# A change to a kernel

A Trainium2 kernel in Tile for eight cores. Each change is traced through the code before it is run; then its result is given, and at the end why.

## The inputs

From the reference program:

~~~python
D_MODEL = 2048
BATCH = 1
SEQ = 256
DEPTH = 2
CHUNK = 64
EPS = 1e-6
A_BLOCK = 128
A_GROUPS = 4
A_WIDTH = D_MODEL // 2
A_GROUP_DIM = A_WIDTH // A_GROUPS
B_WINDOWS = (2, 4, 8, 16)
B_GROUPS = len(B_WINDOWS)
B_WIDTH = D_MODEL // 2
B_GROUP_DIM = B_WIDTH // B_GROUPS
EVEN_IN = 2 * A_WIDTH + B_WIDTH
EVEN_MIX = A_WIDTH + B_WIDTH
C_HEADS = 16
C_HEAD_DIM = 128
C_WIDTH = C_HEADS * C_HEAD_DIM
Q_BLOCK = 128
ODD_IN = 3 * C_WIDTH + C_HEADS
D_FF = 5632
CONV_WIDTH = 3
N_EVEN = (DEPTH + 1) // 2
N_ODD = DEPTH // 2
kernel_name = 'hybrid_gmlp_pool_fox_encoder'
_drawn_inputs = setup_float32
def setup_float32(seed: int = 0) -> dict:
    key = jax.random.key(0)
    ks = jax.random.split(key, 20)
    f32 = jnp.float32
    def nrm(k, shape, scale):
        return jax.random.normal(k, shape, f32) * scale
    return {
        'x': nrm(ks[0], (BATCH, SEQ, D_MODEL), 1.0),
        'norm_mix_g': 1.0 + nrm(ks[1], (DEPTH, D_MODEL), 0.05),
        'norm_ffn_g': 1.0 + nrm(ks[2], (DEPTH, D_MODEL), 0.05),
        'final_norm_g': 1.0 + nrm(ks[3], (D_MODEL,), 0.05),
        'w_in_even': nrm(ks[4], (N_EVEN, D_MODEL, EVEN_IN), D_MODEL ** -0.5),
        'ln_v_g': 1.0 + nrm(ks[5], (N_EVEN, A_GROUPS, A_GROUP_DIM), 0.05),
        'ln_v_b': nrm(ks[6], (N_EVEN, A_GROUPS, A_GROUP_DIM), 0.02),
        'w_spatial': nrm(ks[7], (N_EVEN, A_GROUPS, A_BLOCK, A_BLOCK), A_BLOCK ** -0.5),
        'b_spatial': 1.0 + nrm(ks[8], (N_EVEN, A_GROUPS, A_BLOCK), 0.1),
        'w_pool': nrm(ks[9], (N_EVEN, B_GROUPS, B_GROUP_DIM, B_GROUP_DIM), B_GROUP_DIM ** -0.5),
        'pool_scale': 1.0 + nrm(ks[10], (N_EVEN, B_WIDTH), 0.1),
        'w_out_even': nrm(ks[11], (N_EVEN, EVEN_MIX, D_MODEL), EVEN_MIX ** -0.5),
        'w_in_odd': nrm(ks[12], (N_ODD, D_MODEL, ODD_IN), D_MODEL ** -0.5),
        'b_forget': jax.random.uniform(ks[13], (N_ODD, C_HEADS), f32, 1.0, 5.0),
        'w_out_odd': nrm(ks[14], (N_ODD, C_WIDTH, D_MODEL), C_WIDTH ** -0.5),
        'w_up': nrm(ks[15], (DEPTH, D_MODEL, 2 * D_FF), D_MODEL ** -0.5),
        'conv_w': nrm(ks[16], (DEPTH, CONV_WIDTH, 2 * D_FF), CONV_WIDTH ** -0.5),
        'conv_b': nrm(ks[17], (DEPTH, 2 * D_FF), 0.02),
        'w_down': nrm(ks[18], (DEPTH, D_FF, D_MODEL), D_FF ** -0.5),
    }
def setup_float32(seed=0):
    import zlib
    import numpy as np
    out = dict(_drawn_inputs(seed))
    spreads = {}
    factors = {'ln_v_g': 3.074, 'ln_v_b': 7.312, 'conv_b': 3.409}
    for name, (base, spread) in spreads.items():
        noise = np.random.default_rng([zlib.crc32(name.encode()), seed]).standard_normal(out[name].shape)
        drawn = base * np.exp(spread * noise) if base else spread * noise
        out[name] = __import__('jax').numpy.asarray(drawn.astype(out[name].dtype))
    for name, factor in factors.items():
        out[name] = (out[name] * factor).astype(out[name].dtype)
    return out
def setup_inputs():
    return {k: jnp.asarray(v).astype(jnp.bfloat16) for k, v in setup_float32(0).items()}
~~~

## The kernel

This version passes the check below.

~~~python
import numpy as np
import ml_dtypes
from concourse import mybir
import concourse.bass as bass
bf = mybir.dt.bfloat16
f32 = mybir.dt.float32
AF = mybir.ActivationFunctionType
ALU = mybir.AluOpType
AX = mybir.AxisListType
ET = mybir.EngineType
GROUPS = [list(range(8))]
D, KB, T = 2048, 16, 128
FF, FC = 5632, 704
EPS = 1e-6
WINDOWS = (2, 4, 8, 16)
def input_shard_spec():
    ab = ("core_a", "core_b")
    al = ("core_a", "core_b", "hbm")
    return {
        "w_spatial": (None, ab, None, None),
        "b_spatial": (None, ab, None),
        "ln_v_g": (None, ab, None),
        "ln_v_b": (None, ab, None),
        "w_pool": (None, ab, None, None),
        "pool_scale": (None, ab),
        "w_out_odd": (None, al, None),
        "w_down": (None, al, None),
    }
def _tables():
    b16 = ml_dtypes.bfloat16
    k = np.arange(128)
    ident = np.eye(128)
    neg_u = -(k[:, None] <= k[None, :]).astype(np.float64)
    neg_1 = -np.ones((128, 128))
    mask = np.where(k[None, :] > k[:, None], -1e30, 0.0)
    m32 = np.arange(32)
    sel = [((k[:, None] % 16 == m32[None, :] % 16) & (m32[None, :] // 16 == c)) for c in range(2)]
    oh = np.zeros((128, 4, 128))
    for n in range(4):
        for c in range(2):
            for j in range(4):
                oh[n * 8 + c * 4 + j, n, (k // 32 == j) & ((k % 32) // 16 == c)] = 1
    const = np.concatenate([neg_u, neg_1, mask], axis=1).astype(b16)
    sel = np.concatenate(sel, axis=1).astype(b16)
    oh = oh.reshape(128, 512)[0:32].astype(b16)
    e = ((k[:, None] % 16 == k[None, :] % 16) / D).astype(np.float32)
    tab = np.zeros((8, 128, 5, 128), b16)
    for core in range(8):
        if core % 2 == 0:
            tab[core, :, 0] = ident
            continue
        w = WINDOWS[core // 2]
        s, t = k[:, None], k[None, :]
        cnt = np.minimum(k + 1, w)
        inside = ((s <= t) & (s > t - w)).astype(np.float64)
        b0 = inside / cnt - ident
        hi = b0.astype(b16)
        tab[core, :, 1] = hi
        tab[core, :, 2] = b0 - hi.astype(np.float64)
        tab[core, :, 3] = inside / w - ident
        tab[core, :, 4] = (s - 128 > t - w) / w
    return ident.astype(b16), const, sel, oh, e, tab
def kernel(tc, ins, outs):
    from contextlib import ExitStack
    with ExitStack() as st:
        _body(tc, tc.nc, ins, outs[0], st)
def _sync_dep(tc, frm, to, why):
    tc.add_manual_dep(frm.ins, to.ins.name, mybir.DependencyInfo(mybir.DependencyClass.Sync, mybir.DependencyReason.DATA), reason=why)
class _Side:
    def __init__(self, gen):
        self.gen, self.ready, self.done, self.result = gen, 0.0, False, None
    def step(self, weave):
        try:
            cost, wait = next(self.gen)
            weave.t += cost
            self.ready = weave.t + wait
        except StopIteration as e:
            self.done, self.result = True, e.value
class _Weave:
    def __init__(self):
        self.t, self.sides = 0.0, []
    def start(self, gen):
        s = _Side(gen)
        s.step(self)
        self.sides.append(s)
        return s
    def tick(self, cost):
        self.t += cost
        for s in self.sides:
            while not s.done and s.ready <= self.t:
                s.step(self)
        self.sides = [s for s in self.sides if not s.done]
    def finish(self, side):
        while not side.done:
            self.t = max(self.t, side.ready)
            self.tick(0.0)
        return side.result
def _body(tc, nc, ins, out, st):
    pid = nc.sync.partition_id()
    gpid = nc.gpsimd.partition_id()
    ident_np, const_np, sel_np, oh_np, e_np, tab_np = _tables()
    sel_d = nc.inline_tensor(sel_np, name="tab_sel")
    oh_d = nc.inline_tensor(oh_np, name="tab_oh")
    ident_d = nc.inline_tensor(ident_np, name="tab_ident")
    const_d = nc.inline_tensor(const_np, name="tab_const")
    e_d = nc.inline_tensor(e_np, name="tab_e")
    tab_d = nc.inline_tensor(tab_np, name="tab_core")
    wp = st.enter_context(tc.sbuf_pool(name="weights", bufs=1))
    ap_ = st.enter_context(tc.sbuf_pool(name="acts", bufs=1))
    sc = st.enter_context(tc.sbuf_pool(name="scratch", bufs=2))
    ps_mm = st.enter_context(tc.psum_pool(name="ps_mm", bufs=4))
    ps_tr = st.enter_context(tc.psum_pool(name="ps_tr", bufs=3))
    ps_f = st.enter_context(tc.psum_pool(name="ps_f", bufs=1))
    def mm_tile():
        return ps_mm.tile([128, 512], f32, name="mm")
    def tr_tile():
        return ps_tr.tile([128, 4, 128], bf, name="tr")
    x = ins["x"]
    W = _Weave()
    big = []
    limit = [4000]
    def load(dst, src, kb, after=None):
        i = nc.sync.dma_start(out=dst, in_=src)
        acc = 0
        for j, k in reversed(big):
            acc += k
            if acc >= limit[0]:
                _sync_dep(tc, i, j, "load window")
                break
        if gate[0] is not None:
            _sync_dep(tc, i, gate[0], "load gate")
        big.append((i, kb))
        return i
    gate = [None]
    xin = [sc.tile([128, D], bf, name=f"xin{n}", tag="psum_out") for n in range(2)]
    idt = ap_.tile([128, 128], bf, name="idt")
    ident = idt[:]
    g0row = ap_.tile([16, 128], bf, name="g0row")
    nc.gpsimd.dma_start(out=idt[:], in_=ident_d[:, :])
    nc.scalar.dma_start(out=xin[0][:, 0:1024], in_=x[0, 0:128, 0:1024])
    nc.scalar.dma_start(out=xin[0][:, 1024:2048], in_=x[0, 0:128, 1024:2048])
    nc.scalar.dma_start(out=g0row[:], in_=ins["norm_mix_g"][0].rearrange("(k p) -> k p", p=128))
    nc.scalar.preload_act_table_set("gelu_and_others")
    wsr = ap_.tile([128, 128], bf, name="wsr")
    bsr = ap_.tile([128, 1], bf, name="bsr")
    craw = ap_.tile([8, 2, 704], bf, name="craw")
    for v in range(2):
        nc.gpsimd.dma_start(out=craw[0:6, v, :], in_=ins["conv_w"].rearrange("l j c -> j l c")[:, :, bass.ds(gpid * FC + v * FF, FC)])
        nc.gpsimd.dma_start(out=craw[6:8, v, :], in_=ins["conv_b"][:, bass.ds(gpid * FC + v * FF, FC)])
    grow = ap_.tile([32, 256], bf, name="grow")
    nc.gpsimd.dma_start(out=grow[0:16, :], in_=ins["norm_ffn_g"].rearrange("l (r f) -> (l r) f", f=256))
    nc.gpsimd.dma_start(out=grow[16:24, :], in_=ins["norm_mix_g"][1].rearrange("(r f) -> r f", f=256))
    nc.gpsimd.dma_start(out=grow[24:32, :], in_=ins["final_norm_g"].rearrange("(r f) -> r f", f=256))
    wie = ins["w_in_even"][0].rearrange("(k p) n -> p k n", p=128)
    lng = ap_.tile([128, 256], bf, name="lng")
    lnb = ap_.tile([128, 256], bf, name="lnb")
    win = {}
    for c, base in (("v", (pid // 2) * 256 + 1024), ("u", (pid // 2) * 256 + (pid % 2) * 2048)):
        win[c] = []
        for q in range(2):
            w = wp.tile([128, 8, 256], bf, name=f"win{c}{q}")
            load(w[:], wie[:, 8 * q:8 * q + 8, bass.ds(base, 256)], 512)
            win[c].append(w)
        if c == "v":
            load(wsr[:], ins["w_spatial"][0, 0], 32)
            load(lng[:], ins["ln_v_g"][0, 0].partition_broadcast(128), 64)
            load(lnb[:], ins["ln_v_b"][0, 0].partition_broadcast(128), 64)
    load(xin[1][:], x[0, 128:256, :], 512)
    with nc.allow_non_contiguous_dma(reason="128 biases"):
        load(bsr[:], ins["b_spatial"][0].rearrange("o p -> p o"), 16)
    tab = ap_.tile([128, 5, 128], bf, name="tab")
    load(tab[:], tab_d[bass.ds(pid, 1)].squeeze(0), 160)
    wpl = ap_.tile([128, 2, 256], bf, name="wpl")
    load(wpl[:], ins["w_pool"][0, 0].rearrange("(c p) o -> p c o", p=128), 128)
    pscr = ap_.tile([128, 256], bf, name="pscr")
    load(pscr[:], ins["pool_scale"][0].partition_broadcast(128), 64)
    xob = sc.tile([128, D], bf, name="xob", tag="ag", bufs=1)
    for n in range(2):
        load(xob[32 * n:32 * n + 16, :], x[0, bass.ds(pid * 16 + n * 128, 16), :], 64)
    selt = ap_.tile([128, 64], bf, name="selt")
    load(selt[:], sel_d[:, :], 32)
    sel = [selt[:, 0:32], selt[:, 32:64]]
    em = ap_.tile([128, 128], f32, name="em")
    load(em[:], e_d[:, :], 64)
    oht = ap_.tile([32, 512], bf, name="oht")
    load(oht[:], oh_d[:, :], 16)
    onehot = oht[:].rearrange("p (n m) -> p n m", n=4)
    wo_e = [wp.tile([128, D], bf, name=f"woe{i}") for i in range(2)]
    for i in range(2):
        load(wo_e[i][:], ins["w_out_even"][0][bass.ds((pid // 2) * 256 + (pid % 2) * 1024 + i * 128, 128), :], 512)
    ct = ap_.tile([128, const_np.shape[1]], bf, name="ct")
    neg_u1 = ct[:, 0:256]
    neg_u = ct[:, 0:128]
    cmask = ct[:, 256:384]
    bfr = ap_.tile([128, 2], bf, name="bfr")
    gn = ap_.tile([128, 4, 256], bf, name="gn")
    G_FFN0, G_FFN1, G_MIX1, G_FINAL = range(4)
    limit[0] = 900
    def load_up(l, ch, t):
        src = ins["w_up"][l].rearrange("(k p) n -> p k n", p=128)
        o, wd, nk = ((0, 256, 8), (256, 448, 4))[ch]
        t[ch] = [[], []]
        for q in range(16 // nk):
            for v in range(2):
                w = wp.tile([128, nk, wd], bf, name=f"up{ch}{v}_{q}")
                load(w[:], src[:, q * nk:q * nk + nk, bass.ds(pid * FC + v * FF + o, wd)], 128 * nk * wd * 2 // 1024)
                t[ch][v].append(w)
                yield
    def up_w(t, v, m, k, width=128):
        ch, o = (0, m * 128) if m < 2 else (1, (m - 2) * 128)
        nk = 8 if ch == 0 else 4
        return t[ch][v][k // nk][:, k % nk, o:o + width]
    def down_tile(l, i):
        alias = ["winv0", "winv1", "winu0", "winu1", "woe0", "woe1"]
        w = wp.tile([128, D], bf, name=f"dn{l}_{i}", tag=f"dn{i}" if l == 0 else alias[i])
        if i == 5:
            nc.vector.memset(w[0:64, 0:1024], 0.0)
            nc.vector.memset(w[0:64, 1024:2048], 0.0)
        return w
    pad = down_tile(0, 5)
    def load_down(l):
        tiles = []
        for i in range(6):
            w = pad if (l, i) == (0, 5) else down_tile(l, i)
            if i < 5:
                load(w[:], ins["w_down"][l, i * 128:i * 128 + 128, :], 512)
            else:
                load(w[64:128, :], ins["w_down"][l, 640:704, :], 256)
            tiles.append(w)
        return tiles
    def load_in_odd():
        src = ins["w_in_odd"][0].rearrange("(k p) n -> p k n", p=128)
        tiles = {}
        wf = wp.tile([128, KB, 2], bf, name="wiof")
        with nc.allow_non_contiguous_dma(reason="two forget columns"):
            load(wf[:], src[:, :, bass.ds(pid * 2 + 3 * 2048, 2)], 64)
        for s in (2, 0, 1):
            tiles[s] = []
            for q in range(2):
                w = wp.tile([128, 8, 256], bf, name=f"wio{s}_{q}")
                load(w[:], src[:, 8 * q:8 * q + 8, bass.ds(pid * 256 + s * 2048, 256)], 512)
                tiles[s].append(w)
        tiles['f'] = wf
        return tiles
    up, dn = {0: {}, 1: {}}, {}
    mhalf = ap_.tile([128, 1], f32, name="mhalf")
    nc.vector.memset(mhalf[:], -0.5)
    def rstd_of(dst, src, scale, eps=EPS):
        v = sc.tile([128, 1], f32, name="rs_v")
        nc.vector.tensor_scalar(v[:], src, scale, eps, ALU.mult, ALU.add)
        nc.gpsimd.tensor_tensor(dst, v[:], mhalf[:], ALU.pow)
    hts = {}
    def new_ht(n):
        h = sc.tile([128, KB, T + 2], bf, name="ht", bufs=3)
        if n == 0:
            nc.vector.memset(h[:, :, 0:2], 0.0)
        else:
            nc.vector.tensor_copy(h[:, :, 0:2], hts[0][:, :, T:T + 2])
        hts[n] = h
        return h
    xres = [ap_.tile([128, 256], f32, name=f"xres{n}") for n in range(2)]
    wst = ap_.tile([128, 128], bf, name="wst")
    bs = ap_.tile([128, 1], f32, name="bs")
    wps = ap_.tile([128, 2, 256], bf, name="wps")
    bfg = ap_.tile([128, 2], f32, name="bfg")
    cc = ap_.tile([128, 11, 8], f32, name="cc")
    gt0 = ap_.tile([128, KB], f32, name="gt0")
    def setup_even():
        t1 = tr_tile()
        nc.tensor.transpose(t1[:, 0, :], wsr[:], ident)
        nc.vector.tensor_copy(wst[:], t1[:, 0, :])
        nc.vector.memset(wst[64:128, 0:64], 0.0)
        nc.vector.tensor_copy(bs[:], bsr[:])
    def setup_wps():
        nc.vector.tensor_tensor(wps[:], wpl[:], pscr[:].unsqueeze(1).to_broadcast([128, 2, 256]), ALU.mult)
    def setup_late():
        for i in range(0, 4, 2):
            m = mm_tile()
            for a in range(2):
                nc.tensor.matmul(m[:, a * 256:a * 256 + 256], onehot[0:32, i + a, :], grow[:], start=True, stop=True)
            nc.vector.tensor_copy(gn[:, i:i + 2, :].rearrange("p a b -> p (a b)"), m[:])
        m = mm_tile()
        for n in range(2):
            for c in range(2):
                for j in range(4):
                    o = c * 1024 + j * 256
                    nc.tensor.matmul(m[32 * j:32 * j + 32, n * 256:n * 256 + 256], sel[c][32 * n:32 * n + 16, :], xob[32 * n:32 * n + 16, o:o + 256], start=c == 0, stop=c == 1, tile_position=(32 * n, 32 * j), skip_group_check=True)
            nc.vector.tensor_copy(xres[n][:], m[:, n * 256:n * 256 + 256])
    def setup_conv():
        t2 = tr_tile()
        t2v = t2[:].rearrange("p a b -> p (a b)")
        for m in range(5):
            nc.tensor.transpose(t2v[:, 16 * m:16 * m + 8], craw[:, 0, m * 128:m * 128 + 128], ident[0:8, 0:8])
            nc.tensor.transpose(t2v[:, 16 * m + 8:16 * m + 16], craw[:, 1, m * 128:m * 128 + 128], ident[0:8, 0:8])
        nc.tensor.transpose(t2v[0:64, 80:88], craw[:, 0, 640:704], ident[0:8, 0:8])
        nc.tensor.transpose(t2v[64:128, 80:88], craw[:, 1, 640:704], ident[0:8, 0:8])
        nc.vector.tensor_copy(cc[:].rearrange("p a b -> p (a b)"), t2v[:, 0:88])
    delay = [0.0]
    def exchange(n, p_t, gi, last=False, sent=None):
        r = sc.tile([128, D], bf, name="rcv", tag="rcv", bufs=1)
        with tc.collective(replica_groups=GROUPS, shared_outs=[r[:]], sems=1, stream=f"fold{n}") as col:
            (rs_,) = col.sems
            inc = col.remote_dma_broadcast_einops(r[:], p_t[:], remote_sem=rs_, rearrange="R (S p) f -> S (R p) f")
            col.wait_inc(rs_, inc, acquire=[r[:]])
        yield 0.0, 3.0 + delay[0]
        f = ps_f.tile([128, 512], f32, name="fold")
        for c in range(2):
            for j in range(4):
                o = c * 1024 + j * 256
                nc.tensor.matmul(f[32 * j:32 * j + 32, 0:256], sel[c], r[:, o:o + 256], start=c == 0, stop=c == 1, tile_position=(0, 32 * j), skip_group_check=True)
        xr = xres[n]
        nc.vector.tensor_tensor(xr[:], f[:, 0:256], xr[:], ALU.add)
        yield 0.4, 0.4
        junk = sc.tile([128, 256], bf, name="junk2", bufs=1)
        ssq = sc.tile([128, 1], f32, name="ssq2")
        nc.scalar.activation(junk[:], xr[:], AF.Square, accum_out=ssq[:])
        xg = sc.tile([128, 256], f32, name="xg", bufs=1)
        nc.vector.tensor_tensor(xg[:], xr[:], gn[:, gi, :], ALU.mult)
        yield 0.0, 0.5
        nc.tensor.matmul(f[:, 256:257], em[:], ssq[:], start=True, stop=True, skip_group_check=True)
        rs = sc.tile([128, 1], f32, name="rs2")
        rstd_of(rs[:], f[:, 256:257], 1.0)
        yield 0.2, 0.8
        h = sc.tile([32, 1024], bf, name="hsend", bufs=1)
        for j in range(4):
            dst, src, sca = h[:, 256 * j:256 * j + 256], xg[32 * j:32 * j + 32, :], rs[32 * j:32 * j + 32]
            if j % 2 == 0:
                done = nc.scalar.activation(dst, src, AF.Copy, scale=sca)
            else:
                nc.vector.tensor_scalar(dst, src, sca, None, ALU.mult)
        a = sc.tile([128, D], bf, name="ag", bufs=1)
        with tc.collective(replica_groups=GROUPS, shared_outs=[a[:]], sems=1, stream=f"norm{n}") as col:
            (rs_,) = col.sems
            inc = col.remote_dma_broadcast_einops(a[:], h[:], remote_sem=rs_, repeat="R (c p) f -> S (R p) (c f)", sizes={"c": 2})
            col.wait_inc(rs_, inc, acquire=[a[:]])
        if sent is not None:
            sent(done)
        if last:
            nc.sync.dma_start(out=out[0, n * 128:n * 128 + 128, :], in_=a[:])
            return None
        yield 0.0, 3.0 + delay[0]
        ht = new_ht(n)
        for b in range(4):
            t = tr_tile()
            for i in range(4):
                kk = 4 * b + i
                nc.tensor.transpose(t[:, i, :], a[:, kk * 128:kk * 128 + 128], ident)
            dst = ht[:, 4 * b:4 * b + 4, 2:T + 2]
            if b % 2 == 0:
                nc.vector.tensor_copy(dst, t[:])
            else:
                nc.scalar.activation(dst, t[:], AF.Copy)
            yield 0.3, 0.3
        return ht
    evac = [None]
    def out_proj(lhs, rhs):
        p_t = sc.tile([128, D], bf, name="psum_out", tag="psum_out")
        nk = len(lhs)
        for pair in range(2):
            ms = [mm_tile() for _ in range(2)]
            for i in range(2):
                o = (2 * pair + i) * 512
                for k in range(nk - 1):
                    nc.tensor.matmul(ms[i][:], lhs[k], rhs[k][:, o:o + 512], start=k == 0, stop=False)
                W.tick(0.265 * (nk - 1))
            for i in range(2):
                o = (2 * pair + i) * 512
                nc.tensor.matmul(ms[i][:], lhs[nk - 1], rhs[nk - 1][:, o:o + 512], start=nk == 1, stop=True)
                if i == 0:
                    nc.vector.tensor_copy(p_t[:, o:o + 512], ms[i][:])
                else:
                    evac[0] = nc.scalar.activation(p_t[:, o:o + 512], ms[i][:], AF.Copy)
            W.tick(0.53)
        return p_t
    class Even:
        p_keep = {}
        def __init__(self, n):
            self.n = n
        def norm(self):
            junk = sc.tile([128, D], bf, name="junk", tag="rcv", bufs=1)
            ssq = sc.tile([128, 1], f32, name="ssq")
            nc.scalar.activation(junk[:], xin[self.n][:], AF.Square, accum_out=ssq[:])
            self.ssq = ssq
        def rstd(self):
            self.rs = sc.tile([128, 1], f32, name="rsx")
            rstd_of(self.rs[:], self.ssq[:], 1.0 / D)
        def xt(self, parts=(0, 1, 2, 3)):
            n = self.n
            if parts[0] == 0:
                self.ht = sc.tile([128, KB, T + 2], bf, name="ht", bufs=3)
            for b in parts:
                t = tr_tile()
                for i in range(4):
                    kk = 4 * b + i
                    nc.tensor.transpose(t[:, i, :], xin[n][:, kk * 128:kk * 128 + 128], ident)
                nc.vector.tensor_tensor(self.ht[:, 4 * b:4 * b + 4, 2:T + 2], t[:], gt0[:, 4 * b:4 * b + 4].unsqueeze(2).to_broadcast([128, 4, 128]), ALU.mult)
                W.tick(0.3)
        def mm(self, c, halves=(0, 1)):
            if halves[0] == 0:
                self.m = mm_tile()
            for q in halves:
                for k in range(8 * q, 8 * q + 8):
                    nc.tensor.matmul(self.m[:, 0:256], self.ht[:, k, 2:T + 2], win[c][q][:, k % 8, :], start=k == 0, stop=k == KB - 1)
                W.tick(1.05)
        def v(self):
            zv = sc.tile([128, 256], f32, name="zv", bufs=1)
            nc.scalar.activation(zv[:], self.m[:, 0:256], AF.Gelu, scale=self.rs[:])
            bst = sc.tile([128, 6], f32, name="bst")
            nc.vector.bn_stats(bst[:], zv[:])
            mv = sc.tile([128, 2], f32, name="mv")
            nc.vector.bn_aggr(mv[:], bst[:])
            vn = sc.tile([128, 256], f32, name="vn", bufs=1)
            rs = sc.tile([128, 1], f32, name="rsv")
            rstd_of(rs[:], mv[:, 1:2], 1.0)
            nc.vector.scalar_tensor_tensor(vn[:], zv[:], mv[:, 0:1], lng[:], ALU.subtract, ALU.mult)
            self.vl = sc.tile([128, 256], bf, name="vl")
            nc.vector.scalar_tensor_tensor(self.vl[:], vn[:], rs[:], lnb[:], ALU.mult, ALU.add)
        def u(self):
            pt = sc.tile([128, 256], bf, name="ptok")
            self.p_keep[self.n] = pt
            nc.scalar.activation(pt[:], self.m[:, 0:256], AF.Copy, scale=self.rs[:])
            self.ut = sc.tile([128, 256], bf, name="ut")
            nc.scalar.activation(self.ut[:], self.m[:, 0:256], AF.Gelu, scale=self.rs[:])
        def gate(self):
            g = mm_tile()
            nc.tensor.matmul(g[:, 0:256], wst[:], self.vl[:], start=True, stop=True)
            self.ya = sc.tile([128, 256], bf, name="ya")
            nc.vector.scalar_tensor_tensor(self.ya[:], g[:, 0:256], bs[:], self.ut[:], ALU.add, ALU.mult)
            W.tick(0.15)
        def pool(self):
            n = self.n
            d = mm_tile()
            bands = [(0, 1), (0, 2)] if n == 0 else [(1, 3), (0, 4)]
            for i in range(2):
                for a, (src, b) in enumerate(bands):
                    nc.tensor.matmul(d[:, i * 128:i * 128 + 128], self.p_keep[src][:, i * 128:i * 128 + 128], tab[:, b, :], start=a == 0, stop=a == 1)
            self.d = sc.tile([128, 2, 128], bf, name="dpool")
            nc.scalar.activation(self.d[:].rearrange("p a b -> p (a b)"), d[:, 0:256], AF.Copy)
            W.tick(0.27)
        def combine(self):
            y = mm_tile()
            for i in range(2):
                cs = slice(i * 128, i * 128 + 128)
                for a in range(2):
                    nc.tensor.matmul(y[:, cs], wps[:, a, cs], self.d[:, a, :], start=a == 0, stop=False)
                nc.tensor.matmul(y[:, cs], self.ya[:, cs], tab[:, 0, :], start=False, stop=True)
            self.yt = sc.tile([128, 2, 128], bf, name="yt")
            for i in range(2):
                if i == 0:
                    nc.vector.tensor_copy(self.yt[:, i, :], y[:, 0:128])
                else:
                    nc.scalar.activation(self.yt[:, i, :], y[:, 128:256], AF.Copy)
            W.tick(0.4)
        def project(self):
            return out_proj([self.yt[:, 0, :], self.yt[:, 1, :]], wo_e)
    act5 = [[ap_.tile([128, 128], bf, name=f"act5_{l}_{n}") for n in range(2)] for l in range(2)]
    for l in range(2):
        for n in range(2):
            nc.vector.memset(act5[l][n][0:64, :], 0.0)
    held = []
    def flush(keep=0):
        while len(held) > keep:
            held.pop(0)()
    def conv(dst, psum, l, m, then=None):
        tap = lambda j: cc[:, m, 2 * j + l:2 * j + l + 1]
        c1 = sc.tile([128, 128], f32, name="cv1", bufs=3)
        nc.scalar.activation(c1[:], psum[:, 2:130], AF.Identity, scale=tap(2), bias=tap(3))
        c2 = sc.tile([128, 128], f32, name="cv2", bufs=3)
        nc.vector.scalar_tensor_tensor(c2[:], psum[:, 1:129], tap(1), c1[:], ALU.mult, ALU.add)
        def last():
            nc.vector.scalar_tensor_tensor(dst, psum[:, 0:128], tap(0), c2[:], ALU.mult, ALU.add)
            if then is not None:
                then()
        flush()
        held.append(last)
    def ffn_up(l, n, ht, blocks):
        lhs = []
        for m in blocks:
            if m < 5:
                cg = sc.tile([128, 128], f32, name="cg", bufs=2)
                cvv = sc.tile([128, 128], bf, name="cvv", bufs=3)
                sg = sc.tile([128, 128], bf, name="sg", bufs=3)
                ac = sc.tile([128, 128], bf, name=f"act{m}")
                after = (lambda sg=sg, cg=cg: nc.scalar.activation(sg[:], cg[:], AF.Silu),
                         lambda sg=sg, cvv=cvv, ac=ac: nc.vector.tensor_tensor(ac[:], sg[:], cvv[:], ALU.mult))
                for half, dst in enumerate((cg, cvv)):
                    m_t = mm_tile()
                    for k in range(KB):
                        nc.tensor.matmul(m_t[:, 0:130], up_w(up[l], half, m, k), ht[:, k, :], start=k == 0, stop=k == KB - 1)
                        if k % 8 == 7:
                            W.tick(0.54)
                    conv(dst[:], m_t[:, 0:130], l, 2 * m + half, after[half])
                lhs.append(ac[:])
            else:
                m_t = mm_tile()
                for k in range(KB):
                    for half in range(2):
                        nc.tensor.matmul(m_t[64 * half:64 * half + 64, 0:130], up_w(up[l], half, m, k, 64), ht[:, k, :], start=k == 0, stop=k == KB - 1, tile_position=(0, 64 * half), skip_group_check=True)
                    if k % 8 == 7:
                        W.tick(0.54)
                cg = sc.tile([128, 128], f32, name="cg", bufs=2)
                sg = sc.tile([128, 128], f32, name="sg5", bufs=1)
                ac = act5[l][n]
                def after5(cg=cg, sg=sg, ac=ac):
                    nc.scalar.activation(sg[64:128, :], cg[0:64, :], AF.Silu)
                    nc.vector.tensor_tensor(ac[64:128, :], sg[64:128, :], cg[64:128, :], ALU.mult)
                conv(cg[:], m_t[:, 0:130], l, 10, after5)
                lhs.append(ac[:])
        flush()
        return lhs
    kv = {}
    def odd(n, ht):
        mv = mm_tile()
        for k in range(KB):
            nc.tensor.matmul(mv[:, 0:2], ht[:, k, 2:T + 2], wio['f'][:, k, :], start=k == 0, stop=k == KB - 1)
        W.tick(0.6)
        z = sc.tile([128, 2], f32, name="fz")
        nc.vector.tensor_tensor(z[:], mv[:, 0:2], bfg[:], ALU.add)
        e = sc.tile([128, 2], f32, name="fe")
        nc.vector.tensor_scalar(e[:], z[:], -1.0, None, ALU.mult)
        nc.vector.tensor_tensor(e[:], z[:], e[:], ALU.min)
        nc.scalar.activation(e[:], e[:], AF.Exp)
        l1 = sc.tile([128, 2], f32, name="fl")
        nc.scalar.activation(l1[:], e[:], AF.Ln, bias=1.0)
        lf = sc.tile([128, 2], f32, name="flf")
        nc.vector.scalar_tensor_tensor(lf[:], z[:], 0.0, l1[:], ALU.min, ALU.subtract)
        hi = sc.tile([128, 2, 128], bf, name="lhi")
        nc.vector.tensor_copy(hi[:], lf[:].unsqueeze(2).to_broadcast([128, 2, 128]))
        lo = sc.tile([128, 2, 128], bf, name="llo")
        nc.vector.tensor_tensor(lo[:], lf[:].unsqueeze(2).to_broadcast([128, 2, 128]), hi[:], ALU.subtract)
        m2 = mm_tile()
        for k in range(KB):
            nc.tensor.matmul(m2[:, 0:256], ht[:, k, 2:T + 2], wio[2][k // 8][:, k % 8, :], start=k == 0, stop=k == KB - 1)
            if k % 4 == 3:
                W.tick(0.53)
        vt = sc.tile([128, 2, 128], bf, name="vt")
        nc.scalar.activation(vt[:].rearrange("p a b -> p (a b)"), m2[:, 0:256], AF.Copy)
        qt = sc.tile([128, 2, 128], bf, name="qt")
        kt = sc.tile([128, 2, 128], bf, name="kt")
        kv[n] = (kt, vt, hi, lo)
        kl = 128 * (n + 1)
        ss = []
        for a in range(2):
            for b in range(2):
                m1 = mm_tile()
                for k in range(KB):
                    nc.tensor.matmul(m1[:, 0:128], wio[b][k // 8][:, k % 8, a * 128:a * 128 + 128], ht[:, k, 2:T + 2], start=k == 0, stop=k == KB - 1)
                    if k % 8 == 7:
                        W.tick(0.53)
                if b == 0:
                    nc.scalar.activation(qt[:, a, :], m1[:, 0:128], AF.Copy, scale=128.0 ** -0.5)
                else:
                    nc.vector.tensor_copy(kt[:, a, :], m1[:, 0:128])
            if a == 0:
                continue
            for h in range(2):
                ss.append(logits(n, h, qt, hi, lo))
        pbs = [softmax(ss[h], kl) for h in range(2)]
        W.tick(2.2)
        att = []
        pts = []
        for h in range(2):
            t = tr_tile()
            for b in range(n + 1):
                nc.tensor.transpose(t[:, b, :], pbs[h][:, b * 128:b * 128 + 128], ident)
            ptt = sc.tile([128, 2, 128], bf, name="ptt")
            if h == 0:
                nc.vector.tensor_copy(ptt[:, 0:n + 1, :], t[:, 0:n + 1, :])
            else:
                nc.scalar.activation(ptt[:, 0:n + 1, :], t[:, 0:n + 1, :], AF.Copy)
            pts.append(ptt)
        for h in range(2):
            o = mm_tile()
            for b in range(n + 1):
                nc.tensor.matmul(o[:, 0:128], kv[b][1][:, h, :], pts[h][:, b, :], start=b == 0, stop=b == n)
            at = sc.tile([128, 128], bf, name=f"att{h}")
            if h == 0:
                nc.vector.tensor_copy(at[:], o[:, 0:128])
            else:
                nc.scalar.activation(at[:], o[:, 0:128], AF.Copy)
            att.append(at[:])
            W.tick(0.5)
        return out_proj(att, wo_o)
    def logits(n, a, qt, hi, lo):
        s = mm_tile()
        for b in range(n + 1):
            nc.tensor.matmul(s[:, b * 128:b * 128 + 128], qt[:, a, :], kv[b][0][:, a, :], start=b == 0, stop=False, skip_group_check=True)
        if n == 1:
            for x_ in kv[0][2:]:
                nc.tensor.matmul(s[:, 0:256], x_[:, a, :], neg_u1, start=False, stop=False, skip_group_check=True)
        dg = s[:, n * 128:n * 128 + 128]
        for x_ in (hi, lo):
            nc.tensor.matmul(dg, x_[:, a, :], neg_u, start=False, stop=False, skip_group_check=True)
        nc.tensor.matmul(dg, ident, cmask, start=False, stop=True, skip_group_check=True)
        W.tick(0.4)
        return s
    def softmax(s, kl):
        mx = sc.tile([128, 1], f32, name="mx")
        nc.vector.reduce_max(mx[:], s[:, 0:kl], axis=AX.X)
        nc.vector.tensor_scalar(mx[:], mx[:], -1.0, None, ALU.mult)
        pe = sc.tile([128, 256], f32, name="pe", bufs=2)
        sm = sc.tile([128, 1], f32, name="smx")
        nc.scalar.activation(pe[:, 0:kl], s[:, 0:kl], AF.Exp, bias=mx[:], accum_out=sm[:])
        nc.vector.reciprocal(sm[:], sm[:])
        pb = sc.tile([128, 256], bf, name="pb")
        nc.vector.tensor_scalar(pb[:, 0:kl], pe[:, 0:kl], sm[:], None, ALU.mult)
        return pb
    def program():
        t0 = tr_tile()
        nc.tensor.transpose(t0[:, 0, 0:KB], g0row[:], ident[0:16, 0:16])
        nc.vector.tensor_copy(gt0[:], t0[:, 0, 0:KB])
        e0, e1 = Even(0), Even(1)
        def some(gen, k):
            for _ in range(k):
                next(gen, None)
        upA0, upB0 = load_up(0, 0, up[0]), load_up(0, 1, up[0])
        def some_gated(instr, *counts):
            gate[0] = instr
            for gen, k in zip((upA0, upB0), counts):
                some(gen, k)
            gate[0] = None
        def rest(instr):
            some_gated(instr, 0, 9)
            dn[0] = load_down(0)
            load(ct[:], const_d[:, :], 100)
            load(bfr[:], ins["b_forget"][0, bass.ds(pid * 2, 2)].partition_broadcast(128), 8)
            wio.update(load_in_odd())
            for i in range(2):
                wo_o.append(wp.tile([128, D], bf, name=f"woo{i}"))
                load(wo_o[i][:], ins["w_out_odd"][0, i * 128:i * 128 + 128, :], 512)
        limit[0] = 900
        t0 = tr_tile()
        e0, e1 = Even(0), Even(1)
        e0.norm()
        nc.tensor.transpose(t0[:, 0, 0:KB], g0row[:], ident[0:16, 0:16])
        nc.vector.tensor_copy(gt0[:], t0[:, 0, 0:KB])
        e0.xt()
        e0.rstd()
        e0.mm("v")
        e0.v()
        setup_even()
        e0.mm("u")
        e0.u()
        e0.gate()
        e1.xt((0, 1, 2))
        e0.pool()
        e1.xt((3,))
        setup_wps()
        e1.norm()
        e1.rstd()
        e0.combine()
        setup_late()
        e1.mm("v")
        e1.v()
        e1.mm("u", (0,))
        some(upA0, 2)
        x0 = W.start(exchange(0, e0.project(), G_FFN0, sent=lambda i: some_gated(i, 0, 2)))
        some_gated(evac[0], 2)
        e1.mm("u", (1,))
        e1.u()
        e1.gate()
        W.tick(0.5)
        e1.pool()
        W.tick(0.8)
        e1.combine()
        W.tick(0.6)
        x1 = W.start(exchange(1, e1.project(), G_FFN0, sent=rest))
        some_gated(evac[0], 0, 2)
        setup_conv()
        nc.scalar.preload_act_table_set("silu_and_others")
        delay[0] = 1.0
        A = (0, 1)
        h0 = W.finish(x0)
        a0 = ffn_up(0, 0, h0, A)
        h1 = W.finish(x1)
        a1 = ffn_up(0, 1, h1, A)
        some(load_up(1, 0, up[1]), 9)
        a0 += ffn_up(0, 0, h0, (2, 3, 4, 5))
        a1 += ffn_up(0, 1, h1, (2, 3))
        x0 = W.start(exchange(0, out_proj(a0, dn[0]), G_MIX1))
        a1 += ffn_up(0, 1, h1, (4, 5))
        some(load_up(1, 1, up[1]), 9)
        dn[1] = load_down(1)
        x1 = W.start(exchange(1, out_proj(a1, dn[0]), G_MIX1))
        nc.scalar.preload_act_table_set("natural_log_exp_and_others")
        nc.vector.tensor_copy(bfg[:], bfr[:])
        h0 = W.finish(x0)
        y0 = W.start(exchange(0, odd(0, h0), G_FFN1))
        h1 = W.finish(x1)
        y1 = W.start(exchange(1, odd(1, h1), G_FFN1))
        nc.scalar.preload_act_table_set("silu_and_others")
        h0 = W.finish(y0)
        a0 = ffn_up(1, 0, h0, (0, 1, 2, 3, 4, 5))
        x0 = W.start(exchange(0, out_proj(a0, dn[1]), G_FINAL, True))
        h1 = W.finish(y1)
        a1 = ffn_up(1, 1, h1, (0, 1, 2, 3, 4, 5))
        x1 = W.start(exchange(1, out_proj(a1, dn[1]), G_FINAL, True))
        W.finish(x0)
        W.finish(x1)
    wio, wo_o = {}, []
    with tc.manual_schedule(engines={ET.PE, ET.Activation, ET.DVE}):
        program()
~~~

## The check

Each version is built for the chip and then run in the instruction-level simulator with its race detector on. The run must end, and the outputs must be finite and agree with the reference within bounds. A version can fail by a data race, a semaphore race, a deadlock, NaN or inf, wrong values, a read of memory that it has not written, or a refusal by the build. The simulator fills memory that was never written with NaN and refuses most reads of bytes that still belong to an earlier tile. Tile gives a tile its slot at its first write; tiles of one tag take their slots in the order in which the code first writes them, while other ready work may be reordered; a deadlock over slots is found when the kernel is built.

## Change 1, to the kernel above

~~~diff
--- before.py
+++ after.py
@@ -195,7 +195,7 @@
     bfr = ap_.tile([128, 2], bf, name="bfr")
     gn = ap_.tile([128, 4, 256], bf, name="gn")
     G_FFN0, G_FFN1, G_MIX1, G_FINAL = range(4)
-    limit[0] = 900
+    limit[0] = 880
     def load_up(l, ch, t):
         src = ins["w_up"][l].rearrange("(k p) n -> p k n", p=128)
         o, wd, nk = ((0, 256, 8), (256, 448, 4))[ch]
@@ -614,13 +614,8 @@
             for _ in range(k):
                 next(gen, None)
         upA0, upB0 = load_up(0, 0, up[0]), load_up(0, 1, up[0])
-        def some_gated(instr, *counts):
-            gate[0] = instr
-            for gen, k in zip((upA0, upB0), counts):
-                some(gen, k)
-            gate[0] = None
-        def rest(instr):
-            some_gated(instr, 0, 9)
+        def rest():
+            some(upB0, 9)
             dn[0] = load_down(0)
             load(ct[:], const_d[:, :], 100)
             load(bfr[:], ins["b_forget"][0, bass.ds(pid * 2, 2)].partition_broadcast(128), 8)
@@ -628,7 +623,7 @@
             for i in range(2):
                 wo_o.append(wp.tile([128, D], bf, name=f"woo{i}"))
                 load(wo_o[i][:], ins["w_out_odd"][0, i * 128:i * 128 + 128, :], 512)
-        limit[0] = 900
+        limit[0] = 880
         t0 = tr_tile()
         e0, e1 = Even(0), Even(1)
         e0.norm()
@@ -649,23 +644,21 @@
         e1.norm()
         e1.rstd()
         e0.combine()
+        e1.mm("v", (0,))
+        some(upA0, 4)
+        x0 = W.start(exchange(0, e0.project(), G_FFN0))
+        e1.mm("v", (1,))
+        e1.v()
+        e1.mm("u")
         setup_late()
-        e1.mm("v")
-        e1.v()
-        e1.mm("u", (0,))
-        some(upA0, 2)
-        x0 = W.start(exchange(0, e0.project(), G_FFN0, sent=lambda i: some_gated(i, 0, 2)))
-        some_gated(evac[0], 2)
-        e1.mm("u", (1,))
         e1.u()
         e1.gate()
-        W.tick(0.5)
         e1.pool()
-        W.tick(0.8)
+        W.tick(0.3)
         e1.combine()
-        W.tick(0.6)
-        x1 = W.start(exchange(1, e1.project(), G_FFN0, sent=rest))
-        some_gated(evac[0], 0, 2)
+        W.tick(0.3)
+        x1 = W.start(exchange(1, e1.project(), G_FFN0))
+        rest()
         setup_conv()
         nc.scalar.preload_act_table_set("silu_and_others")
         delay[0] = 1.0
~~~

### Trace

1. The diff, hunk by hunk.
   - `limit[0]` goes from 900 to 880 in both places. It touches only the load-window dependencies among sync-queue loads.
   - `some_gated` goes, and `rest` loses its argument and gate. `gate[0]` now stays `None`. Tiles touched: `up0*`, `up1*`, `dn*`, `ct`, `bfr`, `wio*`, `woo*`.
   - `setup_late()` moves from before `e1.mm("v")` to after `e1.mm("u")`. It writes `gn`, `xres[0]` and `xres[1]`, and reads `grow`, `oht`, `selt` and `xob` (tag "ag").
   - `x0 = W.start(...)` moves up to between the two halves of `e1.mm("v")`, and loses its `sent` callback.
   - The `W.tick` values after `e1.gate`, `e1.pool` and `e1.combine` change.
   - `x1` starts without `sent`, and `rest()` follows it directly.

2. The limit. `load` walks `big` backwards and, once `acc >= limit[0]`, makes the new load wait for an earlier one. With up loads of 512 KB, 512 is below both limits and 1024 is above both, so both pick the second load back. Every such edge points from an older load to a newer one on one issuing queue. No cycle can come from it.

3. The gates. Each `gate[0]` edge made a load wait for `evac[0]` or for `done`, that is, for a ScalarE instruction. Were those edges protecting data? The gated loads fill `up*`, `dn0_*`, `ct`, `bfr`, `wio*` and `woo*`. For l == 0, `down_tile` uses `tag=f"dn{i}"` with no alias, and the other names are first uses in a `bufs=1` pool. None of them replaces a live tile, so the gates paced traffic only.

4. The load counts. `upA0` yields 16 // 8 * 2 = 4 times. `some(upA0, 4)` runs to the fourth yield, after the fourth load, so all four are issued. `upB0` has 4 * 2 = 8 loads, and `some(upB0, 9)` exhausts it inside `rest()`. All come before `ffn_up(0, 0, h0, A)`, and `up_w` finds every index. `sent=None` skips the callback, and `done` is then simply unused. `def rest()` is called with no argument. The names close.

5. PSUM tiles of tag "mm". `e1.mm("v", (0,))` opens `self.m`, and then `e0.project()` takes four more `mm` tiles against `bufs=4`. Can the open tile block the projection? `self.m` plus `ms[0]`, `ms[1]` of pair 0 and `ms[0]` of pair 1 fill four slots. The fifth tile needs one free slot, and pair 0's tiles are released by their copies into `p_t`. Those copies are placed before pair 1 on DVE and ACT and wait only for pair 0's matmuls. If slots were instead reused strictly in rotation, the fifth tile would wait for the slot of `self.m`, whose reader `e1.v` comes later. The Tile scheduler takes slots from a free pool, so rotation does not apply. Before the change, `e1.mm("u", (0,))` held one tile open in the same place across the projection, with the same count of five.

6. The moved writer. Who reads what `setup_late` writes? Inside `exchange`:
   - `xr = xres[n]`, then `nc.vector.tensor_tensor(xr[:], f[:, 0:256], xr[:], ALU.add)` after the first yield.
   - `nc.vector.tensor_tensor(xg[:], xr[:], gn[:, gi, :], ALU.mult)` after the second yield.

   The generator runs these when `W.tick` reaches their ready time, so the place in program order must be computed from the ticks.

7. The clock of x0. `e0.project()` is evaluated before `W.start`, so its ticks are already spent; call the clock then T. `W.start` calls `s.step`, which runs `exchange` through the broadcast and `wait_inc` to `yield 0.0, 3.0 + delay[0]`. `delay[0]` is 0.0 here, since it becomes 1.0 only after `setup_conv()`. So `ready = T + 3.0`.

8. The ticks that follow, by `Even.mm`, which ends each half with `W.tick(1.05)`:
   - `e1.mm("v", (1,))`: one half, T + 1.05. Not ready.
   - `e1.v()`: no tick.
   - `e1.mm("u")`: halves (0, 1). After the first, T + 2.10, not ready. After the second, T + 3.15.

   T + 3.15 >= T + 3.0, so `while not s.done and s.ready <= self.t: s.step(self)` fires inside the last tick of `e1.mm("u")`. Only after `e1.mm` returns does the program reach `setup_late()`.

9. What that step emits. It allocates `f`, issues eight fold matmuls, and then emits the add with `xr` as input and output, where `xr` is `xres[0]`. Has anything written `xres[0]`? It is created by `ap_.tile([128, 256], f32, name=f"xres{n}")`. Its only writers in the code are this add and `nc.vector.tensor_copy(xres[n][:], m[:, n * 256:n * 256 + 256])` in `setup_late`. No memset and no load touch it. The add thus reads 256 fp32 per partition that nothing has written.

10. Could reordering rescue it? `program()` runs under `tc.manual_schedule` with PE, ACT and DVE listed, and both the add and the copy are DVE instructions. Tile takes dependencies from traced order: the later `tensor_copy` into `xres[0]` becomes a write after a read and a write, ordered behind the add. The read therefore precedes the write on every schedule.

11. The aftermath. The step yields 0.4, 0.4, giving t = T + 3.55 and ready T + 3.95. `setup_late()` then runs and overwrites `xres[0]` with the bare input residual, so the folded sum of the even layer is lost for tokens 0–127. `e1.gate` brings T + 3.70, and `e1.pool` T + 3.97, where the Square and the `gn` multiply are emitted. Hence `gn` is written in time; only the add is early. Even with zero-filled memory the block would lose its mixing contribution.

12. The other users of `setup_late`. `xob` holds the "ag" slot, and `a` of x0 claims that tag after its third yield, later than T + 3.97. So `xob` is still whole when `setup_late` reads it. `xres[1]` is written before x1 starts, so exchange 1 reads initialised data.

13. Weighing. Certain and earliest: the read of unwritten `xres[0]` by the fold add, 0.15 on the weave clock before its writer is reached. After it would come the lost fold, giving wrong values. The unwritten bytes are NaN in the simulator, and the later copy replaces them before `xg` is formed; the uninitialised read itself is what should be reported. The forecast is a failure by a read of memory never written.

Verdict before the run: it reads memory that it has not written, or goes out of bounds (chance of passing: 3 in 100).

### Result

The version read memory that it had not written, or went out of bounds.

~~~text
concourse.bass_interp.WorkerFailure: Worker process crashed during simulation: 1 (exit code 1), 2 (exit code 1), 3 (exit code 1), 4 (exit code 1), 5 (exit code 1), 6 (exit code 1), 7 (exit code 1)
Worker 1 raised RuntimeError: Attempt to read data for sbuf tensor xres0_178 (id: 34) accessed memory that's uninitialized
(The other workers' errors are in this exception's `raised`, and on stderr.)
~~~

## Trying a fix

Steps 8 to 10 already find this fault: the `xres0_178` of worker 1's message is `xres[0]`, read by the fold add that T + 3.15 sets off before `setup_late()` writes it. The writer must precede that tick but may stay behind the first projection, so it goes directly after `e1.v()`.

~~~diff
--- before.py
+++ after.py
@@ -650,6 +650,6 @@
         e1.mm("v", (1,))
         e1.v()
+        setup_late()
         e1.mm("u")
-        setup_late()
         e1.u()
         e1.gate()
~~~

At T + 1.05 `setup_late()` fills `xres` and `gn`, and the first fold add follows at T + 3.15. Its three `mm` tiles come after the reader of the open `v` tile and before the `u` tile, so four slots suffice. `xob` is read before x0 claims "ag". The remaining risk is a fault hidden behind the crash, in the removed gates or the altered ticks; the ordering of the shared tiles makes one unlikely. Chance of passing: 90 in 100.

The patched version passed the check.

The run bears out the cause for the check: with the copy traced before the fold add, the version passes. It says nothing of a chip, on which the patched version was not run. The patch cures the fault and keeps the early start of x0; it gives up only the place of `setup_late()` behind the `u` matmuls. Directly after `e0.combine()`, its place before the change, would also put the writer first.

## Why change 1 failed

By the code, `W.tick` sets the trace order, and Tile takes its dependencies from that order, so a writer must be traced before the tick that releases its reader. Before the change `setup_late()` ran before x0 was started, which no tick could upset.

By the code a chip would be harmed: the later copy overwrites the folded sum, and the residual loses the even layer for tokens 0 to 127. Not run.

The trace in hindsight. Steps 7 to 10 decide it, and their clock values recount correctly.

- Step 2: "both pick the second load back" does not hold for every up load. The `upB0` loads are 448 KB; two in a row make 896, so 880 takes the second back and 900 the third.
- Step 3: "The gated loads fill" `dn0_*`, `ct` and the rest is false. `some_gated` clears `gate[0]` before `load_down`, so only `up` loads were gated.
- Step 5: that pair 0's copies "wait only for pair 0's matmuls" is not exact. They write `p_t`, which shares tag "psum_out" with `xin`, so its first write also waits for a slot that `xin` held. The readers of both `xin` tiles are traced before `e0.project()`, so the step's conclusion stands.
- Step 12: "after its third yield" should be the fourth, after `rstd_of`.
- Step 13: "0.15 on the weave clock before its writer is reached" is false. 0.15 is the excess of T + 3.15 over the ready time; `setup_late()` is reached at T + 3.55.

The patched version keeps step 5's five `mm` tiles and passes, which settles that doubt for the check.

To carry over. When setup code is moved across the start of a generator that a tick clock advances, add the ticks from the start to the new place, with the costs of any generator steps run on the way, and compare the sum with the ready time of the first step that reads what the setup writes.
